# A change to a kernel

A Trainium2 kernel in Tile. Each change is traced through the code before it is run; then its result is given, and at the end why.

## The inputs

From the reference program:

~~~python
D_MODEL = 1024
BATCH = 1
SEQ = 512
DEPTH = 2
HEAD_DIM = 64
ROPE_THETA = 10000.0
NORM_EPS = 1e-6
BLOCK = 128
A_HEADS = 6
IDX_HEADS = 8
IDX_DIM = 64
TOPK_MAX = 256
B_GROUPS = ((128, 1), (512, 4), (2048, 16))
B_HEADS_PER_GROUP = 4
B_HEADS = B_HEADS_PER_GROUP * len(B_GROUPS)
C_HEADS = 8
C_KV_HEADS = 2
C_WINDOW = 128
N_BRANCHES = 3
D_FF = 4 * D_MODEL
IN_WIDTHS = (A_HEADS * HEAD_DIM, HEAD_DIM, HEAD_DIM,
             IDX_HEADS * IDX_DIM, IDX_DIM, IDX_HEADS,
             B_HEADS * HEAD_DIM, B_HEADS * HEAD_DIM, B_HEADS * HEAD_DIM,
             C_HEADS * HEAD_DIM, C_KV_HEADS * HEAD_DIM, C_KV_HEADS * HEAD_DIM,
             N_BRANCHES * D_MODEL)
IN_WIDTH = sum(IN_WIDTHS)
kernel_name = "hybrid_gated_dsa_dilated_sinkswa"
_drawn_inputs = setup_inputs
def setup_inputs(seed: int = 0) -> dict:
    key = jax.random.key(seed)
    ks = jax.random.split(key, 15)
    def normal(k, shape, scale):
        return jax.random.normal(k, shape, jnp.float32) * scale
    def gain(k, shape):
        return 1.0 + 0.05 * jax.random.normal(k, shape, jnp.float32)
    x = normal(ks[0], (BATCH, SEQ, D_MODEL), 1.0)
    positions = jnp.tile(jnp.arange(SEQ, dtype=jnp.int32)[None, :], (BATCH, 1))
    return {
        "x": x,
        "positions": positions,
        "attn_norm": gain(ks[1], (DEPTH, D_MODEL)),
        "w_in": normal(ks[2], (DEPTH, D_MODEL, IN_WIDTH), D_MODEL ** -0.5),
        "idx_k_norm": gain(ks[3], (DEPTH, IDX_DIM)),
        "sinks": normal(ks[4], (DEPTH, C_HEADS), 0.5),
        "w_a": normal(ks[5], (DEPTH, A_HEADS * HEAD_DIM, D_MODEL), (A_HEADS * HEAD_DIM) ** -0.5),
        "w_b": normal(ks[6], (DEPTH, B_HEADS_PER_GROUP * HEAD_DIM, D_MODEL), (B_HEADS_PER_GROUP * HEAD_DIM) ** -0.5),
        "w_c": normal(ks[7], (DEPTH, C_HEADS * HEAD_DIM, D_MODEL), (C_HEADS * HEAD_DIM) ** -0.5),
        "w_o": normal(ks[8], (DEPTH, D_MODEL, D_MODEL), D_MODEL ** -0.5),
        "mlp_norm": gain(ks[9], (DEPTH, D_MODEL)),
        "w_up": normal(ks[10], (DEPTH, D_MODEL, D_FF), D_MODEL ** -0.5),
        "w_down": normal(ks[11], (DEPTH, D_FF, D_MODEL), D_FF ** -0.5),
        "final_norm": gain(ks[12], (D_MODEL,)),
    }
def setup_inputs(seed=0):
    import zlib
    import numpy as np
    out = dict(_drawn_inputs(seed))
    spreads = {}
    factors = {'idx_k_norm': 3.559, 'sinks': 8.0}
    for name, (base, spread) in spreads.items():
        noise = np.random.default_rng([zlib.crc32(name.encode()), seed]).standard_normal(out[name].shape)
        drawn = base * np.exp(spread * noise) if base else spread * noise
        out[name] = __import__('jax').numpy.asarray(drawn.astype(out[name].dtype))
    for name, factor in factors.items():
        out[name] = (out[name] * factor).astype(out[name].dtype)
    return out
~~~

## The kernel

This version passes the check below. Parts that the changes do not touch are left out, as marked.

~~~python
import math
from fractions import Fraction
from contextlib import ExitStack
from itertools import chain
import numpy as np
import concourse.bacc as _bacc
import concourse.bass as bass
import concourse.tile as tile
from concourse import mybir
from concourse._compat import with_exitstack
from concourse.bass_utils import run_bass_kernel_spmd
from concourse.masks import make_identity
F32 = mybir.dt.float32
F32R = mybir.dt.float32r
BF16 = mybir.dt.bfloat16
I32 = mybir.dt.int32
AF = mybir.ActivationFunctionType
ALU = mybir.AluOpType
P = 128
T = 512
NT = 4
D = 1024
NK = 8
HD = 64
DEPTH = 2
EPS = 1e-6
NEG = -1.0e30
TAKEN = -3.0e38
TOPK = 128
SC = 0.125
OFF_A, OFF_IQ, OFF_IK = 0, 512, 1024
OFF_BQ, OFF_BK, OFF_BV = 1096, 1864, 2632
OFF_CQ, OFF_CK = 3400, 3912
OFF_G = 4168
def f32(ap):
    return ap.bitcast(F32)
class Trunk:
    def __init__(self, ctx, tc, ins, out):
        self.tc, self.nc, self.ins, self.out = tc, tc.nc, ins, out
        pool = lambda n, **kw: ctx.enter_context(tc.tile_pool(name=n, **kw))
        self.cp = pool("cp", bufs=1)
        self.sb = pool("sb", bufs=2)
        self.ps = pool("ps", bufs=2, space=bass.MemoryType.PSUM)
        self.dr = pool("dr", bufs=1, space=bass.MemoryType.DRAM)
        self.n = 0
        self.late = []
    def uid(self, s):
        self.n += 1
        return f"{s}_{self.n}"
    BUFS = dict(a=15, raw=4, hi=5, lo=5, t=6, sg=4, pt=3, lg=3, st=40, mb=3)
    def st(self, shape, tag, dt=F32, bufs=None):
        return self.sb.tile(shape, dt, tag=tag, name=self.uid(tag), bufs=bufs or self.BUFS[tag])
    def arena(self, shape, dt=F32R):
        return self.st(shape, "a", dt)
    def psum(self, shape, tag):
        return self.ps.tile(shape, F32, tag=tag, name=self.uid("ps" + tag),
                            bufs=dict(g=3, l=2, t=2, o=1)[tag])
    def make_ident(self):
        self.ident = self.cp.tile([P, P], F32, name="ident")
        make_identity(self.nc, self.ident)
    def norm_consts(self):
        self.acc1 = self.cp.tile([P, 2 * P], F32, name="acc1")
        self.mhalf = self.cp.tile([P, 1], F32, name="mhalf")
        self.nc.gpsimd.memset(self.mhalf, -0.5)
    def masks(self):
        nc, cp = self.nc, self.cp
        w = self.st([P, 4, P], "t")
        nc.gpsimd.memset(w, 0.0)
        le, gt, ge, d16 = (w[:, i, :] for i in range(4))
        tri = lambda o, pat, cm, base: nc.gpsimd.affine_select(
            out=o, in_=o, pattern=[[pat, P]], compare_op=ALU.is_ge, fill=NEG,
            base=base, channel_multiplier=cm)
        tri(le, -1, 1, 0)
        tri(gt, 1, -1, -1)
        tri(ge, 1, -1, 0)
        it = self.st([P, P], "t", I32)
# ... lines 77 to 81 left out
        self.m_le = cp.tile([P, P], BF16, name="m_le")
        nc.vector.tensor_copy(self.m_le, le)
        self.m_c = cp.tile([P, 2, P], BF16, name="m_c")
        self.m_b0 = cp.tile([P, 2, P], BF16, name="m_b0")
        self.m_b1 = cp.tile([P, 2, P], BF16, name="m_b1")
        for m, x, y in ((self.m_c, gt, le), (self.m_b0, ge, le), (self.m_b1, le, d16)):
            nc.vector.tensor_copy(m[:, 0, :], x)
            nc.vector.tensor_copy(m[:, 1, :], y)
        sel = cp.tile([4, 2, P], F32, name="sel")
# ... lines 91 to 97 left out
        self.sel = cp.tile([4, 2, P], F32R, name="selr")
        nc.vector.tensor_copy(self.sel, sel)
    def load_positions(self):
        pos = self.cp.tile([P, NT], I32, name="pos")
        self.nc.sync.dma_start(pos, self.ins["positions"].rearrange("o (b p) -> p (o b)", p=P))
        return pos
    def inverse_freqs(self):
        inv = self.cp.tile([P, 32], F32, name="inv")
        vals = (10000.0 ** (-np.arange(32) / 32)).astype(np.float32)
        for i in range(32):
            self.nc.gpsimd.memset(inv[:, i : i + 1], float(vals[i]))
        return inv
    def rope_turns(self, pos, inv):
        v = self.nc.vector
        n = NT * 32
        keep = lambda dt=F32: self.arena([P, n], dt)
        posf = self.cp.tile([P, NT], F32, name="posf")
        yield v.tensor_copy(posf, pos)
# ... lines 116 to 120 left out
        yield v.tensor_copy(whole, ang)
        parts = self.arena([P, 4, n], I32)
        yield v.tensor_scalar(parts[:, 0, :], whole, 255, None, op0=ALU.bitwise_and)
        for j in (1, 2):
            yield v.tensor_scalar(parts[:, j, :], whole, 8 * j, 255, op0=ALU.arith_shift_right, op1=ALU.bitwise_and)
        yield v.tensor_scalar(parts[:, 3, :], whole, 24, None, op0=ALU.arith_shift_right)
        pf = self.arena([P, 4, n], F32)
        yield v.tensor_copy(pf, parts)
        wf = keep()
        yield v.tensor_copy(wf, whole)
        s1, s2 = keep(), keep()
        yield v.tensor_tensor(s2, ang, wf, op=ALU.subtract)
        yield v.tensor_scalar(s2, s2, float(np.float32(1 / (2 * math.pi))), None, op0=ALU.mult)
        inv2pi = Fraction(INV_2PI_NUM, 1 << 160)
        for j in range(4):
# ... lines 136 to 138 left out
            if j == 0:
                yield v.tensor_scalar(s1, p, float(c1), None, op0=ALU.mult)
            else:
                yield v.scalar_tensor_tensor(s1, p, float(c1), s1, op0=ALU.mult, op1=ALU.add)
            yield v.scalar_tensor_tensor(s2, p, float(np.float32(float(c - c1))), s2, op0=ALU.mult, op1=ALU.add)
        near = keep()
        def turn_back(x):
            yield v.tensor_scalar(near, x, ROUND, None, op0=ALU.add)
            yield v.scalar_tensor_tensor(x, near, ROUND, x, op0=ALU.subtract, op1=ALU.subtract)
        yield from turn_back(s1)
        yield v.tensor_tensor(s1, s2, s1, op=ALU.subtract)
        yield from turn_back(s1)
        q = keep()
        yield v.tensor_scalar(near, s1, 0.25, None, op0=ALU.is_gt)
        yield v.scalar_tensor_tensor(q, s1, 0.25, near, op0=ALU.add, op1=ALU.subtract)
        self.turns = (s1, q)
    def rope_sines(self, s1, s2):
        nc, cp = self.nc, self.cp
        self.cos = cp.tile([P, NT, 64], F32, name="cos")
        self.sin = cp.tile([P, NT, 64], F32, name="sin")
        two_pi = float(np.nextafter(np.float32(2 * math.pi), np.float32(0)))
        s1v, s2v = (s.rearrange("p (b d) -> p b d", d=32) for s in (s1, s2))
        nc.scalar.activation(self.sin[:, :, 32:64], s1v, AF.Sin, scale=-two_pi)
        nc.scalar.activation(self.sin[:, :, 0:32], s1v, AF.Sin, scale=two_pi)
        for h in range(2):
            nc.scalar.activation(self.cos[:, :, h * 32 : h * 32 + 32], s2v, AF.Sin, scale=two_pi)
    def square_sum(self, h, half):
        nc = self.nc
        ss = self.st([P, 1], "st")
        junk = self.st([P, T], "sg")
        nc.scalar.activation(junk, h[:, half * T : half * T + T], AF.Square, accum_out=ss)
        if half == 0:
            nc.vector.tensor_scalar(ss, ss, D * EPS, None, op0=ALU.add)
        return ss
    def inv_rms(self, h, ss0=None):
        nc = self.nc
        ss0 = ss0 if ss0 is not None else self.square_sum(h, 0)
        ss1 = self.square_sum(h, 1)
        ms = self.st([P, 1], "st")
        nc.vector.tensor_scalar(ms, ss1, ss0, 1.0 / D, op0=ALU.add, op1=ALU.mult)
        rs = self.st([P, 1], "st")
        nc.gpsimd.tensor_tensor(rs, ms, self.mhalf, op=ALU.pow)
        return rs
    def norm(self, h, gb, ss0=None):
        nc = self.nc
        rs = self.inv_rms(h, ss0)
        yield
        for half in range(2):
            u = self.st([P, T], "t")
            s = slice(half * T, half * T + T)
            nc.vector.scalar_tensor_tensor(u, h[:, s], rs, gb[:, s], op0=ALU.mult, op1=ALU.mult)
            yield u
    def gain(self, ap):
        gb = self.arena([P, D], F32)
        self.nc.sync.dma_start(gb, ap.partition_broadcast(P))
        return gb
    def norm_T_steps(self, h, gb, tb, uT, ss0=None, late=False):
        nc = self.nc
        halves = self.norm(h, gb, ss0)
# ... lines 198 to 204 left out
        for half, ps in enumerate(pss):
            hi = uT["hi"][:, half * 4 : half * 4 + 4, tb * P : (tb + 1) * P]
            lo = uT["lo"][:, half * 4 : half * 4 + 4, tb * P : (tb + 1) * P]
            nc.scalar.copy(hi, ps)
            nc.vector.tensor_tensor(lo, ps, f32(hi), op=ALU.subtract)
        yield
    def norm_T(self, *args):
        g = self.norm_T_steps(*args, late=True)
        next(g)
        next(g)
        self.late.append(g)
    def catch_up(self):
        for g in self.late:
            run(g)
        self.late = []
    def load(self, parts, width, lo_eng=None):
        nc = self.nc
        raw = self.st([P, 1024], "raw")
        for dst, src in parts:
            nc.sync.dma_start(dst(raw), src)
        hi = self.st([P, 1024], "hi", F32R)
        lo = self.st([P, 1024], "lo", F32R)
        nc.scalar.copy(hi[:, :width], raw[:, :width])
        (lo_eng or nc.vector).tensor_tensor(lo[:, :width], raw[:, :width], f32(hi[:, :width]), op=ALU.subtract)
        return hi, lo
    def load_chunk(self, w, k0, nk, cols, pool_tiles=()):
        n = sum(c for _, c in cols)
        out = []
        for k in range(k0, k0 + nk, 2):
            parts = []
            off = 0
            for c0, c in cols:
                def dst(raw, off=off, c=c):
                    return raw[:, : 2 * n].rearrange("p (k n) -> p k n", k=2)[:, :, off : off + c]
                parts.append((dst, w[k * P : (k + 2) * P, c0 : c0 + c].rearrange("(k p) n -> p k n", p=P)))
                off += c
            hi, lo = self.load(parts, 2 * n, self.nc.gpsimd if (k - k0) // 2 in pool_tiles else None)
            for i in range(2):
                out.append((hi[:, i * n : (i + 1) * n], lo[:, i * n : (i + 1) * n]))
        return out
    def mm3(self, out, lhs, rhs, start, stop):
        nc = self.nc
        (lh, ll), (rh, rl) = lhs, rhs
        nc.tensor.matmul(out, lh, rh, start=start, stop=False)
        nc.tensor.matmul(out, lh, rl, start=False, stop=False)
        nc.tensor.matmul(out, ll, rh, start=False, stop=stop)
    def gemm_tok(self, uT, w, cols, tbs, evac, wk=None, pool_tiles=(3,)):
        n = sum(c for _, c in cols)
        wk = wk or self.load_chunk(w, 0, NK, cols, pool_tiles)
        post = None
        for tb in tbs:
            ps = self.psum([P, T], "g")
            for k in range(NK):
                lhs = tuple(uT[x][:, k, tb * P : (tb + 1) * P] for x in ("hi", "lo"))
                self.mm3(ps[:, :n], lhs, wk[k], k == 0, k == NK - 1)
            self.catch_up()
# ... lines 261 to 268 left out
    def rope(self, src, tb, nh, dup=1):
        nc = self.nc
        x = src.rearrange("p (h two d) -> p h two d", two=2, d=32)
        c = self.cos[:, tb : tb + 1, :].to_broadcast([P, nh, 64])
        s = self.sin[:, tb : tb + 1, :].rearrange("p o (two d) -> p o two d", two=2).to_broadcast([P, nh, 2, 32])
        t1 = self.st([P, T], "t")
        t2 = self.st([P, T], "t")
        v1 = t1[:, : nh * 64].rearrange("p (h d) -> p h d", d=64)
        v2 = t2[:, : nh * 64].rearrange("p (h two d) -> p h two d", two=2, d=32)
        nc.vector.tensor_tensor(v1, src.rearrange("p (h d) -> p h d", d=64), c, op=ALU.mult)
        nc.vector.tensor_tensor(v2, x[:, :, ::-1, :], s, op=ALU.mult)
        v2 = t2[:, : nh * 64].rearrange("p (h d) -> p h d", d=64)
        if dup == 1:
            self.last_dve = nc.vector.tensor_tensor(v1, v1, v2, op=ALU.add)
            return t1
        o = self.st([P, T], "t")
        ov = o[:, : nh * dup * 64].rearrange("p (h e d) -> p h e d", e=dup, d=64)
        nc.vector.tensor_tensor(
            ov, v1.unsqueeze(2).to_broadcast([P, nh, dup, 64]),
            v2.unsqueeze(2).to_broadcast([P, nh, dup, 64]), op=ALU.add)
        return o
    def transposes(self, src, n):
        ps = self.psum([P, 4, P], "t")
        for i in range(n):
            self.nc.tensor.transpose(ps[:, i, :], src[:, i * P : (i + 1) * P], self.ident)
        return ps
    def stack_q(self, roped, nh):
        nc = self.nc
        q = self.arena([P, 8, P])[:, :nh, :]
        np_ = nh // 2
        ps = self.transposes(roped, np_)
        for e in range(2):
            src = ps[e * 64 : e * 64 + 64, :np_, :]
            hi = q[0:64, e::2, :]
            nc.scalar.copy(hi, src)
            nc.vector.tensor_tensor(q[64:128, e::2, :], src, f32(hi), op=ALU.subtract)
        return q
    def dup_k(self, roped, n, tb, dst):
        nc = self.nc
        ps = self.transposes(roped, n)
        for i in range(n):
            hi = dst[i][:, 0, tb * P : (tb + 1) * P]
            nc.scalar.copy(hi, ps[:, i, :])
            nc.vector.tensor_tensor(dst[i][:, 1, tb * P : (tb + 1) * P], ps[:, i, :], f32(hi), op=ALU.subtract)
    def stack_v(self, src, dst):
        nc = self.nc
        nc.scalar.copy(dst[:, 0:64], src)
        nc.vector.tensor_tensor(dst[:, 64:128], src, f32(dst[:, 0:64]), op=ALU.subtract)
    def qk(self, out, q, k, c0, n):
        nc = self.nc
        nc.tensor.matmul(out, q, k[:, 0, c0 : c0 + n], start=True, stop=False)
        nc.tensor.matmul(out, q, k[:, 1, c0 : c0 + n], start=False, stop=True)
    def softmax(self, ps_list, masks, n, init=None, sink=None, normalize=True):
        nc = self.nc
        nh = len(ps_list)
# ... lines 324 to 326 left out
        for i, ps in enumerate(ps_list):
            li = lg[:, i * n : (i + 1) * n]
            self.last_dve = nc.vector.tensor_tensor_reduce(
                out=li, in0=ps, in1=masks[i], scale=-SC, scalar=init[i] if init else 3.0e38,
                op0=ALU.add, op1=ALU.min, accum_out=nm[:, i : i + 1])
        for i in range(nh):
# ... lines 333 to 339 left out
        if normalize:
            rd = self.st([P, 4], "st")
            nc.vector.reciprocal(rd[:, :nh], den[:, :nh])
            for i in range(nh):
                li = lg[:, i * n : (i + 1) * n]
                if i % 2:
                    nc.scalar.mul(li, li, rd[:, i : i + 1])
                else:
                    nc.vector.tensor_scalar(li, li, rd[:, i : i + 1], None, op0=ALU.mult)
        return lg, nm, den
    def split_pt(self, ps, n):
        nc = self.nc
        pt = self.st([P, 2, T], "pt", F32R)
        nc.scalar.copy(pt[:, 0, :n], ps)
        self.last_dve = nc.vector.tensor_tensor(pt[:, 1, :n], ps, f32(pt[:, 0, :n]), op=ALU.subtract)
        return pt
    def av_shared(self, pts, vs, n):
        nc = self.nc
        ps = self.psum([P, T], "o")
        for i, (pt, v) in enumerate(zip(pts, vs)):
            nc.tensor.matmul(ps[:, :n], v, pt[:, 0, :n], start=i == 0, stop=False)
            nc.tensor.matmul(ps[:, :n], v, pt[:, 1, :n], start=False, stop=i == len(pts) - 1)
        return ps
    def put_o(self, ps, heads, qb, oT):
        nc = self.nc
        n = len(heads) * P
        t = self.st([P, T], "t")
        nc.scalar.copy(t[0:64, :n], ps[64:128, :n])
        for i, hd in enumerate(heads):
            o = oT(hd // 2)[(hd % 2) * 64 : (hd % 2) * 64 + 64, qb * P : (qb + 1) * P]
            nc.vector.tensor_tensor(o, ps[0:64, i * P : (i + 1) * P], t[0:64, i * P : (i + 1) * P], op=ALU.add)
    def idx_project(self, uT, w, wk=None):
        self.iq = {}
        def ev(tb, ps):
            r = self.rope(ps, tb, 8)
            def post():
                self.iq[tb] = self.stack_q(r, 8)
            return post
        yield from self.gemm_tok(uT, w, [(OFF_IQ, 512)], range(1, NT), ev, wk)
    def small_project(self, uT, w, l):
        nc = self.nc
        self.ikd = self.arena([P, 2, T])
        self.ckd = [self.arena([P, 2, T]) for _ in range(2)]
        self.cv = self.arena([P, NT, 2, P])
        self.iw = {}
        def ev(tb, ps):
            sq = self.st([P, 64], "st64", bufs=4)
            ss = self.st([P, 1], "st")
            nc.scalar.activation(sq, ps[:, 0:64], AF.Square, accum_out=ss)
            ms = self.st([P, 1], "st")
            nc.vector.tensor_scalar(ms, ss, 1.0 / HD, EPS, op0=ALU.mult, op1=ALU.add)
            rs = self.st([P, 1], "st")
            nc.gpsimd.tensor_tensor(rs, ms, self.mhalf, op=ALU.pow)
            ikn = self.st([P, 64], "st64", bufs=4)
            nc.vector.scalar_tensor_tensor(ikn, ps[:, 0:64], rs, self.ikg[l], op0=ALU.mult, op1=ALU.mult)
            iw = self.st([P, 8], "iw", bufs=8)
            nc.vector.tensor_scalar(iw, ps[:, 64:72], float(np.float32(8 ** -0.5)), None, op0=ALU.mult)
            self.iw[tb] = iw
            ck = self.rope(ps[:, 72:200], tb, 2, dup=2)
            for g in range(2):
                self.stack_v(ps[:, 200 + 64 * g : 264 + 64 * g], self.cv[:, tb, g, :])
            ik = self.rope(ikn, tb, 1, dup=2)
            def post():
                self.dup_k(ck, 2, tb, self.ckd)
                self.dup_k(ik, 1, tb, [self.ikd])
            return post
        yield from self.gemm_tok(uT, w, [(OFF_IK, 72), (OFF_CK, 256)], (1, 2, 3, 0), ev)
    def idx_score(self):
        nc = self.nc
        self.score = {}
        acc = self.arena([P, D], F32)
        accs = {3: acc[:, 0:T], 2: acc[:, T : T + 3 * P], 1: self.acc1}
        for qb in (3, 2, 1):
            n = (qb + 1) * P
            acc = accs[qb]
            for h in range(8):
# ... lines 416 to 420 left out
                if h == 0:
                    nc.vector.tensor_scalar(acc[:, :n], rel[:, :n], wcol, None, op0=ALU.mult)
                else:
                    nc.vector.scalar_tensor_tensor(acc[:, :n], rel[:, :n], wcol, acc[:, :n], op0=ALU.mult, op1=ALU.add)
                yield
# ... lines 426 to 445 left out
    def a_project(self, uT, w):
        self.aq = {}
        self.akd = self.arena([P, 2, T])
        self.av = self.arena([P, NT, P])
        def ev(tb, ps):
            self.stack_v(ps[:, 448:512], self.av[:, tb, :])
            r = self.rope(ps[:, :448], tb, 7)
            k2 = self.st([P, T], "t")
            self.nc.vector.tensor_copy(
                k2[:, :P].rearrange("p (e d) -> p e d", e=2),
                r[:, 384:448].unsqueeze(1).to_broadcast([P, 2, 64]))
            def post():
                self.dup_k(k2, 1, tb, [self.akd])
                self.aq[tb] = self.stack_q(r, 6)
            return post
        yield from self.gemm_tok(uT, w, [(OFF_A, 512)], range(NT), ev)
    def a_attend(self):
        nc = self.nc
        self.oA = [self.arena([P, 2, T], F32), self.arena([P, 2, T], F32)]
        oT = lambda p: self.oA[p // 2][:, p % 2, :]
        def unit(qb, h0):
            n = (qb + 1) * P
            lgs, pts = [], []
            def logits():
                for hs in ((h0, h0 + 1), (h0 + 2,)):
                    pss = []
                    for h in hs:
                        ps = self.psum([P, T], "l")
                        self.qk(ps[:, :n], self.aq[qb][:, h, :], self.akd, 0, n)
                        pss.append(ps[:, :n])
                    lg, _, _ = self.softmax(pss, [self.mask_a[qb][:, :n]] * len(hs), n)
                    lgs.extend(lg[:, i * n : (i + 1) * n] for i in range(len(hs)))
            def transpose():
                for sb in range(qb + 1):
                    ps = self.psum([P, 4, P], "t")
                    for i in range(3):
                        nc.tensor.transpose(ps[:, i, :], lgs[i][:, sb * P : (sb + 1) * P], self.ident)
                    pts.append(self.split_pt(ps.rearrange("p h q -> p (h q)")[:, : 3 * P], 3 * P))
            def values():
                ps = self.av_shared(pts, [self.av[:, sb, :] for sb in range(qb + 1)], 3 * P)
                self.put_o(ps, [h0, h0 + 1, h0 + 2], qb, oT)
            return logits, transpose, values
        yield from pipeline([unit(qb, h0) for qb in range(NT) for h0 in (0, 3)])
    def c_project(self, uT, w):
        self.cq = {}
        def ev(tb, ps):
            r = self.rope(ps, tb, 8)
            def post():
                self.cq[tb] = self.stack_q(r, 8)
            return post
        yield from self.gemm_tok(uT, w, [(OFF_CQ, 512)], range(NT), ev, None, ())
    def c_attend(self, l):
        nc = self.nc
        nc.gpsimd.tensor_scalar(self.nsink[l], self.sink[l], -1.0, None, op0=ALU.mult)
        self.oC = [self.arena([P, 2, T], F32), self.arena([P, 2, T], F32)]
        def unit(qb, g):
            b0 = max(qb - 1, 0)
            nb = qb - b0 + 1
            n = nb * P
            mask = self.m_c.rearrange("p b c -> p (b c)")[:, 2 * P - n :]
            lgs, pts = [], []
            def logits():
                pss = []
                for i in range(4):
                    if i % 2 == 0:
                        ps = self.psum([P, T], "l")
                    o = ps[:, (i % 2) * 256 : (i % 2) * 256 + n]
                    self.qk(o, self.cq[qb][:, 4 * g + i, :], self.ckd[g], b0 * P, n)
                    pss.append(o)
                lg, _, _ = self.softmax(
                    pss, [mask] * 4, n,
                    init=[self.nsink[l][:, 4 * g + i : 4 * g + i + 1] for i in range(4)],
                    sink=self.sink[l][:, 4 * g : 4 * g + 4])
                lgs.append(lg)
            def transpose():
                for sb in range(nb):
                    ps = self.psum([P, 4, P], "t")
                    for i in range(4):
                        nc.tensor.transpose(ps[:, i, :], lgs[0][:, i * n + sb * P : i * n + (sb + 1) * P], self.ident)
                    pts.append(self.split_pt(ps.rearrange("p h q -> p (h q)"), T))
            def values():
                ps = self.av_shared(pts, [self.cv[:, b0 + sb, g, :] for sb in range(nb)], T)
                t = self.st([P, T], "t")
                nc.scalar.copy(t[0:64, :], ps[64:128, :])
                half = lambda x, e: x.rearrange("p (j e q) -> p j e q", e=2, q=P)[:, :, e, :]
                for e in range(2):
                    o = self.oC[g][e * 64 : e * 64 + 64, :, qb * P : (qb + 1) * P]
                    nc.vector.tensor_tensor(o, half(ps[0:64, :], e), half(t[0:64, :], e), op=ALU.add)
            return logits, rest, transpose, values
        yield from pipeline([unit(qb, g) for qb in range(NT) for g in range(2)])
    def b_alloc(self):
        self.stat_n = self.st([P, 2, NT, 4], "bst", bufs=6)
        self.stat_c = self.st([P, 2, NT, 4], "bst", bufs=6)
    def b_project(self, uT, w, pr):
        nc = self.nc
        res = {}
        for which, off in (("v", OFF_BV), ("q", OFF_BQ), ("k", OFF_BK)):
            cols = [(off + g * 256 + pr * P, P) for g in range(3)]
            if which != "v":
                full = self.arena([P, 2, T])
                both = [self.arena([P, 2, T]) for _ in range(2)]
                res[which] = [[full[:, e, :] for e in range(2)]] + [[both[e][:, g, :] for e in range(2)] for g in range(2)]
                if which == "q":
                    lo0, lo12 = self.arena([P, 2, T])[:, 0, :], self.arena([P, 2, T])
                    res["ql"] = [lo0, lo12[:, 0, :], lo12[:, 1, :]]
                def ev(tb, ps, which=which, full=full, both=both):
                    r = self.rope(ps[:, :384], tb, 6)
                    s = slice(tb * P, (tb + 1) * P)
                    classes = lambda t: t.rearrange("p g (r j) -> p g r j", r=4)[:, :, :, tb * 32 : tb * 32 + 32]
                    def post():
                        pt = self.transposes(r, 3)
                        src = pt[:, 0, :], pt[:, 1:3, :].rearrange("p g (j r) -> p g r j", r=4)
                        for e in range(2):
                            own, other = slice(e * 64, e * 64 + 64), slice(64 - e * 64, 128 - e * 64)
                            for x, dst in zip(src, (full[:, e, s], classes(both[e]))):
                                nc.scalar.copy(dst[own], x[own])
                            if which == "q":
                                for x, dst in zip(src, (full[:, e, s], classes(both[e]))):
                                    nc.scalar.copy(dst[other], x[own])
                            low = (lo0[own, s], classes(lo12)[own]) if which == "q" else (full[other, e, s], classes(both[e])[other])
                            for x, dst, lo in zip(src, (full[:, e, s], classes(both[e])), low):
                                nc.vector.tensor_tensor(lo, x[own], f32(dst[own]), op=ALU.subtract)
                    return post
            else:
                v0 = self.arena([P, 2, NT, P])
                raw = self.arena([P, NT, 256], F32)
                res["v0"] = v0
                def ev(tb, ps, v0=v0, raw=raw):
                    nc.scalar.copy(v0[:, 0, tb, :], ps[:, 0:P])
                    nc.vector.tensor_tensor(v0[:, 1, tb, :], ps[:, 0:P], f32(v0[:, 0, tb, :]), op=ALU.subtract)
                    t = self.st([P, T], "t")
                    nc.scalar.copy(t[:, :256], ps[:, P:384])
                    nc.sync.dma_start(raw[tb * 32 : tb * 32 + 32, :, :], t[:, :256])
            yield from self.gemm_tok(uT, w, cols, range(NT), ev)
            if which == "v":
                vh = self.arena([P, NT, 256])
                vl = self.arena([P, NT, 256])
                nc.scalar.copy(vh, raw)
                nc.vector.tensor_tensor(vl, raw, f32(vh), op=ALU.subtract)
                res["v1"] = (vh, vl)
        self.b[pr] = res
    def b_attend(self, pr):
        nc = self.nc
        r = self.b[pr]
        ob = self.arena([P, 2, T], F32)
        o0, o1 = ob[:, 0, :], ob[:, 1, :]
        self.ob[pr] = (o0, o1)
        def unit(e, kind, b2, po):
            j = 2 * pr + e
            ep = slice(e * 64, e * 64 + 64)
            def qk(out, g, qs, ks):
                nc.tensor.matmul(out, r["q"][g][e][:, qs], r["k"][g][e][:, ks], start=True, stop=False)
                nc.tensor.matmul(out, r["ql"][g][ep, qs], r["k"][g][e][ep, ks], start=False, stop=True)
            st = self.stat_n if kind == 0 else self.stat_c
            bs = (2 * b2, 2 * b2 + 1)
            nbs = [min(b, 1) + 1 if kind == 0 else 2 for b in bs]
            blocks = [(i, x) for i in range(2) for x in range(nbs[i])]
            tiles = {}
            def logits():
                pss, masks = [], []
                ps = self.psum([P, T], "l")
                for i, b in enumerate(bs):
                    s = slice(b * P, (b + 1) * P)
                    n = nbs[i] * P
                    o = ps[:, i * 256 : i * 256 + n]
                    if kind == 0:
                        qk(o, 0, s, slice((b + 1) * P - n, (b + 1) * P))
                    else:
                        for g in (1, 2):
                            qk(o[:, (g - 1) * P : g * P], g, s, s)
                    m = self.m_b0 if kind == 0 else self.m_b1
                    pss.append(o)
                    masks.append(m.rearrange("p b c -> p (b c)")[:, 256 - n :])
                lg = tiles["lg"] = self.st([P, 1024], "lg")
                for i, b in enumerate(bs):
                    self.last_dve = nc.vector.tensor_tensor_reduce(
                        out=lg[:, i * 256 : i * 256 + nbs[i] * P], in0=pss[i], in1=masks[i], scale=-SC,
                        scalar=3.0e38, op0=ALU.add, op1=ALU.min, accum_out=st[:, 0, b, j : j + 1])
                for i, b in enumerate(bs):
                    li = lg[:, i * 256 : i * 256 + nbs[i] * P]
                    nc.scalar.activation(li, li, AF.Exp, bias=st[:, 0, b, j : j + 1], scale=-1.0,
                                         accum_out=st[:, 1, b, j : j + 1])
            def transpose():
                pt = self.psum([P, 4, P], "t")
                for c, (i, x) in enumerate(blocks):
                    a = i * 256 + x * P
                    nc.tensor.transpose(pt[:, c, :], tiles["lg"][:, a : a + P], self.ident)
                n = len(blocks) * P
                tiles["pt"] = self.split_pt(pt.rearrange("p h q -> p (h q)")[:, :n], n)
            def values():
                if b2 == 0:
                    po.append(self.psum([P, T], "o"))
                for c, (i, x) in enumerate(blocks):
                    b = bs[i]
                    if kind == 0:
                        v = tuple(r["v0"][:, y, b - nbs[i] + 1 + x, e * 64 : e * 64 + 64] for y in (0, 1))
                    else:
                        v = tuple(vv[:, b, x * P + e * 64 : x * P + e * 64 + 64] for vv in r["v1"])
                    rhs = tuple(tiles["pt"][:, y, c * P : (c + 1) * P] for y in (0, 1))
                    self.mm3(po[0][0:64, b * P : (b + 1) * P], v, rhs, x == 0, x == nbs[i] - 1)
                if b2 == 1:
                    nc.scalar.copy((o0, o1)[kind][ep, :], po[0][0:64, :])
            return logits, transpose, values
        units = []
        for e in range(2):
            for kind in range(2):
                po = []
                units += [unit(e, kind, b2, po) for b2 in range(2)]
        yield from pipeline(units)
    def b_merge(self):
        nc = self.nc
        v = nc.vector
        cn = self.st([P, 2, NT, 4], "bst", bufs=6)
        for b in range(NT):
            src = self.stat_c[b * 32 : b * 32 + 32, :, :, :].rearrange("p s r j -> p r s j")
            t = self.st([32, NT, 2, 4], "bt", bufs=4)
            v.tensor_copy(t, src)
            nc.sync.dma_start(cn[:, :, b, :], t)
        nm0, d0 = self.stat_n[:, 0], self.stat_n[:, 1]
        nm1, d1 = cn[:, 0], cn[:, 1]
        s16 = lambda: self.st([P, NT, 4], "s16", bufs=12)
        nM = s16()
        v.tensor_tensor(nM, nm0, nm1, op=ALU.min)
        es = []
        for nm in (nm0, nm1):
            e = s16()
            v.tensor_tensor(e, nM, nm, op=ALU.subtract)
            nc.scalar.activation(e, e, AF.Exp)
            es.append(e)
        a, b_ = s16(), s16()
        v.tensor_tensor(a, es[0], d0, op=ALU.mult)
        v.tensor_tensor(b_, es[1], d1, op=ALU.mult)
        v.tensor_tensor(a, a, b_, op=ALU.add)
        rd = s16()
        v.reciprocal(rd, a)
        rows = []
        for e in es:
            v.tensor_tensor(e, e, rd, op=ALU.mult)
        yield
        for e in es:
            ps = self.psum([P, 4, P], "t")
            for b in range(NT):
                nc.tensor.transpose(ps[0:4, b, :], e[:, b, :], self.ident)
            w = self.st([P, 2, T], "pt", F32R)[0:4]
            pf = ps.rearrange("p b q -> p (b q)")[0:4, :]
            nc.scalar.copy(w[:, 0, :], pf)
            v.tensor_tensor(w[:, 1, :], pf, f32(w[:, 0, :]), op=ALU.subtract)
            rows.append(w)
        yield
        self.oB = self.arena([P, 2, T], F32)
        for pr in range(2):
            o0, o1 = self.ob[pr]
            bc = []
            for w in rows:
                ps = self.psum([P, T], "l")
                nc.tensor.matmul(ps, self.sel[:, pr, :], w[:, 0, :], start=True, stop=False)
                nc.tensor.matmul(ps, self.sel[:, pr, :], w[:, 1, :], start=False, stop=True)
                bc.append(ps)
            t = self.st([P, T], "t")
            v.tensor_tensor(t, o0, bc[0], op=ALU.mult)
            t2 = self.st([P, T], "t")
            v.tensor_tensor(t2.rearrange("p (j r) -> p j r", r=4),
                            bc[1].rearrange("p (j r) -> p j r", r=4),
                            o1.rearrange("p (r j) -> p j r", r=4), op=ALU.mult)
            v.tensor_tensor(self.oB[:, pr, :], t, t2, op=ALU.add)
            yield
    def split_o(self):
        nc = self.nc
        out = []
        for t, n in ((self.oA[0], 2), (self.oA[1], 1), (self.oB, 2), (self.oC[0], 2), (self.oC[1], 2)):
            for i in range(n):
                s = self.arena([P, 2, T])
                nc.scalar.copy(s[:, 0, :], t[:, i, :])
                nc.vector.tensor_tensor(s[:, 1, :], t[:, i, :], f32(s[:, 0, :]), op=ALU.subtract)
                out.append((s[:, 0, :], s[:, 1, :]))
        self.os = (out[0:3], out[3:5], out[5:9])
    def gates(self, uT, w, f, sgs):
        nc = self.nc
        wk = self.load_chunk(w, 0, NK, [(OFF_G + i * D + f * P, P) for i in range(3)], (0, 1, 2, 3))
        for i in range(3):
            ps = self.psum([P, T], "g")
            for k in range(NK):
                lhs = tuple(x[:, i * P : (i + 1) * P] for x in wk[k])
                self.mm3(ps, lhs, (uT["hi"][:, k, :], uT["lo"][:, k, :]), k == 0, k == NK - 1)
                if k == 3:
                    yield
            sg = self.st([P, T], "sg")
            nc.scalar.activation(sg, ps, AF.Tanh, scale=0.5)
            d = self.dr.tile([P, T], F32, name=self.uid("sgd"))
            nc.sync.dma_start(d, sg)
            sgs.append(d)
            yield
    def branches(self, l, f, sgs):
# ... lines 739 to 747 left out
        for d in sgd:
            t = self.st([P, T], "sg")
            nc.sync.dma_start(t, d)
            sgs.append(t)
        for i, (ws, a, os_) in enumerate(((h1, 0, self.os[0]), (h1, 3, self.os[1]), (h2, 0, self.os[2]))):
            ps = self.psum([P, T], "g")
# ... lines 754 to 757 left out
            if i:
                nc.vector.tensor_tensor(sgs[0], sgs[0], sgs[i], op=ALU.add)
        m = self.arena([P, 2, T])
        nc.scalar.activation(m[:, 0, :], sgs[0], AF.Copy, scale=0.5)
        nc.vector.scalar_tensor_tensor(m[:, 1, :], sgs[0], 0.5, f32(m[:, 0, :]), op0=ALU.mult, op1=ALU.subtract)
        self.m.append((m[:, 0, :], m[:, 1, :]))
        yield
    def out_project(self, l, done):
        nc = self.nc
        ss = {}
        for c in range(2):
            wk = self.load_chunk(self.ins["w_o"][l], 0, NK, [(c * T, T)])
            for tb in range(NT):
# ... lines 771 to 777 left out
                if c == 0:
                    ss[tb] = self.square_sum(self.h[tb], 0)
                else:
                    done(tb, ss[tb])
                yield
    def mlp(self, l, uT, done):
        nc = self.nc
        acts, ss = {}, {}
        def finish(i, ps):
            r = self.st([P, T], "t")
            nc.scalar.activation(r, ps, AF.Relu)
            nc.scalar.activation(r, r, AF.Square)
            a = self.arena([P, 2, T])
            nc.scalar.copy(a[:, 0, :], r)
            nc.vector.tensor_tensor(a[:, 1, :], r, f32(a[:, 0, :]), op=ALU.subtract)
            acts[i] = (a[:, 0, :], a[:, 1, :])
        def up_part(wk, i, ps, s):
            for k in range(NK):
                lhs = tuple(x[:, i * P : (i + 1) * P] for x in wk[k])
                self.mm3(ps[:, s], lhs, (uT["hi"][:, k, s], uT["lo"][:, k, s]), k == 0, k == NK - 1)
        def up(c):
            wk = self.load_chunk(self.ins["w_up"][l], 0, NK, [(c * T, T)])
# ... lines 800 to 815 left out
        def down(qd):
            for c in range(2):
                wk = self.load_chunk(self.ins["w_down"][l], qd * NK, NK, [(c * T, T)])
                for tb in (1, 2, 3, 0):
# ... lines 820 to 826 left out
                    if qd == 3:
                        if c == 0:
                            ss[tb] = self.square_sum(self.h[tb], 0)
                        else:
                            done(tb, ss[tb])
                    yield
# ... lines 833 to 836 left out
    def new_uT(self):
        return {x: self.sb.tile([P, NK, T], F32R, tag="uT" + x, name=self.uid("uT"), bufs=1) for x in ("hi", "lo")}
    def params(self):
        nc, cp = self.nc, self.cp
        self.ikg, self.sink, self.nsink = [], [], []
        for l in range(DEPTH):
            g = cp.tile([P, 64], F32, name=f"ikg{l}")
            nc.sync.dma_start(g, self.ins["idx_k_norm"][l].partition_broadcast(P))
            s = cp.tile([P, 8], F32, name=f"sink{l}")
            nc.sync.dma_start(s, self.ins["sinks"][l].partition_broadcast(P))
            ns = cp.tile([P, 8], F32, name=f"nsink{l}")
            self.ikg.append(g)
            self.sink.append(s)
            self.nsink.append(ns)
def run(gen):
    for _ in gen:
        pass
def rest():
    pass
def pipeline(units):
    depth = len(units[0])
    for r in range(len(units) + depth - 1):
        for s in reversed(range(depth)):
            if 0 <= r - s < len(units):
                units[r - s][s]()
        yield
def draw(gen, n):
    for _ in range(n):
        next(gen, None)
def merge(*streams):
    order = sorted(((i + 0.5) / n, j) for j, (_, n) in enumerate(streams) for i in range(n))
    for _, j in order:
        next(streams[j][0], None)
def build(tr):
# ... lines 871 to 873 left out
    order = (1, 2, 3, 0)
    hs = {tb: tr.arena([P, D], F32) for tb in order}
    cols = [(OFF_IQ, 512)]
    ET = mybir.EngineType
    with tr.tc.manual_schedule(engines={ET.SP, ET.Activation, ET.DVE}):
        inv = tr.inverse_freqs()
        nc.sync.dma_start(hs[1], x[0, P : 2 * P, :])
        pos = tr.load_positions()
        gb = tr.gain(ins["attn_norm"][0])
        tr.make_ident()
        tr.norm_consts()
        turns = tr.rope_turns(pos, inv)
        steps = {tb: tr.norm_T_steps(hs[tb], gb, tb, uT) for tb in order}
        def angle(n):
            for _ in range(n):
                next(turns, None)
        load = lambda k, pool=(): tr.load_chunk(ins["w_in"][0], k, 2, cols, pool)
        xload = lambda tb: nc.sync.dma_start(hs[tb], x[0, tb * P : tb * P + P, :])
        angle(8)
        next(steps[1])
        angle(2)
        wk = load(0, (0,))
        xload(2)
        next(steps[1])
        angle(1)
        next(steps[1])
        wk += load(2)
        xload(3)
        next(steps[2])
        wk += load(4, (0,))
        next(steps[2])
        next(steps[3])
        angle(6)
        next(steps[2])
        xload(0)
        angle(2)
        angle(7)
        run(turns)
        wk += load(6)
        next(steps[3])
        next(steps[0])
        tr.rope_sines(*tr.turns)
        next(steps[3])
        next(steps[0])
        next(steps[0])
        tr.params()
    hd = [x[0, tb * P : (tb + 1) * P, :] for tb in range(NT)]
    for l in range(DEPTH):
        w = ins["w_in"][l]
        tr.b, tr.ob, tr.m = {}, {}, []
        tr.b_alloc()
        sgs = [[] for _ in range(NK)]
        gt = chain(*[tr.gates(uT, w, f, sgs[f]) for f in range(NK)])
        run(tr.idx_project(uT, w, wk if l == 0 else None))
        sp, cp = tr.small_project(uT, w, l), tr.c_project(uT, w)
        draw(sp, NT)
        if l == 0:
            tr.masks()
        draw(cp, 1)
        run(sp)
        merge((tr.idx_score(), 28), (cp, 5))
        tk = tr.topk()
        ca = tr.c_attend(l)
        draw(gt, 1)
        merge((ca, 11), (gt, 11))
        bp = tr.b_project(uT, w, 0)
        draw(bp, 1)
        run(ca)
        merge((bp, 15), (tk, 14))
        ba, bp = tr.b_attend(0), tr.b_project(uT, w, 1)
        merge((ba, 10), (gt, 12), (tk, 12))
        draw(bp, 1)
        run(ba)
        merge((bp, 15), (tk, 14))
        ba, ap = tr.b_attend(1), tr.a_project(uT, w)
        merge((ba, 10), (gt, 12), (tk, 12))
        draw(ap, 1)
        run(ba)
        run(tk)
        merge((ap, 5), (tr.b_merge(), 5))
        merge((tr.a_attend(), 11), (gt, 12))
        run(gt)
        tr.split_o()
        for f in range(NK):
            run(tr.branches(l, f, sgs[f]))
        gb = tr.gain(ins["mlp_norm"][l])
        uT = tr.new_uT()
        tr.h = []
        for tb in range(NT):
            h = tr.arena([P, D], F32)
            nc.sync.dma_start(h, hd[tb])
            tr.h.append(h)
        run(tr.out_project(l, lambda tb, ss: tr.norm_T(tr.h[tb], gb, tb, uT, ss)))
        if l + 1 < DEPTH:
            gb2 = tr.gain(ins["attn_norm"][l + 1])
            uT2 = tr.new_uT()
            hd = [tr.dr.tile([P, D], F32, name=f"h_{l}_{tb}") for tb in range(NT)]
            def done(tb, ss):
                tr.norm_T(tr.h[tb], gb2, tb, uT2, ss)
                nc.sync.dma_start(hd[tb], tr.h[tb])
        else:
            gb2 = tr.gain(ins["final_norm"])
            uT2 = None
            def done(tb, ss):
                h, o = tr.h[tb], tr.out[0, tb * P : (tb + 1) * P, :]
                u = [tr.st([P, T], "t") for _ in range(2)]
                nc.vector.tensor_tensor(u[0], h[:, :T], gb2[:, :T], op=ALU.mult)
                rs = tr.inv_rms(h, ss)
                nc.scalar.mul(u[0], u[0], rs)
                nc.vector.scalar_tensor_tensor(u[1], h[:, T:], rs, gb2[:, T:], op0=ALU.mult, op1=ALU.mult)
                for half in range(2):
                    nc.sync.dma_start(o[:, half * T : half * T + T], u[half])
        run(tr.mlp(l, uT, done))
        uT = uT2
ROUND = 1.5 * 2.0 ** 23
INV_2PI_NUM = 232605209918111709774537830547806037080859518310
@with_exitstack
def tile_trunk(ctx: ExitStack, tc: tile.TileContext, *args):
    ins = dict(zip(_INS, args[:-1]))
    build(Trunk(ctx, tc, ins, args[-1]))
_INS = ["x", "positions", "attn_norm", "w_in", "idx_k_norm", "sinks", "w_a", "w_b", "w_c", "w_o",
        "mlp_norm", "w_up", "w_down", "final_norm"]
_OUT = (1, T, D)
def kernel(**inputs):
    nc = _bacc.Bacc("TRN2", target_bir_lowering=False, num_devices=1)
    arrays, args = {}, []
    for name in _INS:
        a = np.ascontiguousarray(inputs[name])
        arrays[f"in_{name}_dram"] = a
        args.append(nc.dram_tensor(f"in_{name}_dram", a.shape, mybir.dt.from_np(a.dtype), kind="ExternalInput").ap())
    out = nc.dram_tensor("out_0_dram", _OUT, F32, kind="ExternalOutput").ap()
    with tile.TileContext(nc) as tc:
        tile_trunk(tc, *args, out)
    if not nc.is_finalized():
        nc.finalize()
    r = run_bass_kernel_spmd(nc, [arrays], core_ids=[0])
    return r.results[0]["out_0_dram"]
~~~

## The check

Each version is built for the chip and then run in the instruction-level simulator with its race detector on. The run must end, and the outputs must be finite and agree with the reference within bounds. A version can fail by a data race, a semaphore race, a deadlock, NaN or inf, wrong values, a read of memory that it has not written, or a refusal by the build. The simulator fills memory that was never written with NaN and refuses most reads of bytes that still belong to an earlier tile. Tile gives a tile its slot at its first write; tiles of one tag take their slots in the order in which the code first writes them, while other ready work may be reordered; a deadlock over slots is found when the kernel is built.

## Change 1, to the kernel above

~~~diff
--- before.py
+++ after.py
@@ -533,6 +533,15 @@
                     nc.vector.tensor_tensor(o, half(ps[0:64, :], e), half(t[0:64, :], e), op=ALU.add)
             return logits, rest, transpose, values
         yield from pipeline([unit(qb, g) for qb in range(NT) for g in range(2)])
+        self.oCd = []
+        for g in range(2):
+            d = self.dr.tile([P, 2, T], F32, name=self.uid("oCd"))
+            nc.sync.dma_start(d, self.oC[g])
+            self.oCd.append(d)
+    def c_reload(self):
+        self.oC = [self.arena([P, 2, T], F32) for _ in range(2)]
+        for g in range(2):
+            self.nc.sync.dma_start(self.oC[g], self.oCd[g])
     def b_alloc(self):
         self.stat_n = self.st([P, 2, NT, 4], "bst", bufs=6)
         self.stat_c = self.st([P, 2, NT, 4], "bst", bufs=6)
@@ -546,8 +555,9 @@
                 both = [self.arena([P, 2, T]) for _ in range(2)]
                 res[which] = [[full[:, e, :] for e in range(2)]] + [[both[e][:, g, :] for e in range(2)] for g in range(2)]
                 if which == "q":
-                    lo0, lo12 = self.arena([P, 2, T])[:, 0, :], self.arena([P, 2, T])
-                    res["ql"] = [lo0, lo12[:, 0, :], lo12[:, 1, :]]
+                    lfull = self.arena([P, 2, T])
+                    lboth = [self.arena([P, 2, T]) for _ in range(2)]
+                    res["ql"] = [[lfull[:, e, :] for e in range(2)]] + [[lboth[e][:, g, :] for e in range(2)] for g in range(2)]
                 def ev(tb, ps, which=which, full=full, both=both):
                     r = self.rope(ps[:, :384], tb, 6)
                     s = slice(tb * P, (tb + 1) * P)
@@ -562,9 +572,15 @@
                             if which == "q":
                                 for x, dst in zip(src, (full[:, e, s], classes(both[e]))):
                                     nc.scalar.copy(dst[other], x[own])
-                            low = (lo0[own, s], classes(lo12)[own]) if which == "q" else (full[other, e, s], classes(both[e])[other])
+                            if which == "q":
+                                low = lfull[:, e, s], classes(lboth[e])
+                            else:
+                                low = full[:, e, s], classes(both[e])
                             for x, dst, lo in zip(src, (full[:, e, s], classes(both[e])), low):
-                                nc.vector.tensor_tensor(lo, x[own], f32(dst[own]), op=ALU.subtract)
+                                at = own if which == "q" else other
+                                nc.vector.tensor_tensor(lo[at], x[own], f32(dst[own]), op=ALU.subtract)
+                                if which == "q":
+                                    nc.scalar.copy(lo[other], f32(lo[own]))
                     return post
             else:
                 v0 = self.arena([P, 2, NT, P])
@@ -595,7 +611,7 @@
             ep = slice(e * 64, e * 64 + 64)
             def qk(out, g, qs, ks):
                 nc.tensor.matmul(out, r["q"][g][e][:, qs], r["k"][g][e][:, ks], start=True, stop=False)
-                nc.tensor.matmul(out, r["ql"][g][ep, qs], r["k"][g][e][ep, ks], start=False, stop=True)
+                nc.tensor.matmul(out, r["ql"][g][e][:, qs], r["k"][g][e][:, ks], start=False, stop=True)
             st = self.stat_n if kind == 0 else self.stat_c
             bs = (2 * b2, 2 * b2 + 1)
             nbs = [min(b, 1) + 1 if kind == 0 else 2 for b in bs]
@@ -951,7 +967,10 @@
         run(ba)
         run(tk)
         merge((ap, 5), (tr.b_merge(), 5))
-        merge((tr.a_attend(), 11), (gt, 12))
+        aa = tr.a_attend()
+        merge((aa, 5), (gt, 6))
+        tr.c_reload()
+        merge((aa, 6), (gt, 6))
         run(gt)
         tr.split_o()
         for f in range(NK):
~~~

### Trace

1. Hunks in order.
 - `c_attend` tail: two DRAM tiles `oCd_N`, [P,2,T] F32 (4 KiB a partition row, 512 KiB each), and two SP DMAs out of `oC[g]`.
 - `c_reload`: two new tiles of tag "a", filled by SP DMA from `oCd`.
 - `b_project` allocation: `lo0`, `lo12` (2 arenas) become `lfull`, `lboth[0..1]` (3 arenas), and `res["ql"]` is now indexed by [g][e].
 - `post`: the low part goes to `lo[at]`, and for q a ScalarE copy fills `lo[other]` from `lo[own]`.
 - `b_attend.qk`: the second matmul takes all 128 partitions.
 - `build`: a_attend is split 5 + 6 with gates 6 + 6, and `c_reload` sits between.

2. When does the spill run? `pipeline` in c_attend has 8 units of depth 4, so 8 + 4 - 1 = 11 yields. `merge((ca, 11), (gt, 11))` stops at the 11th yield, after the last round. `draw(bp, 1)` follows, then `run(ca)` resumes past `yield from` and issues the stores. Every value unit has been issued by then.

3. Are all bytes of `oC[g]` written before the store? The writes are `self.oC[g][e * 64 : e * 64 + 64, :, qb * P : (qb + 1) * P]` for e in 0,1 and qb in 0..3, with both j. That covers 128 partitions x 2 x 512, so the full tile is written. Tile orders the DMA after those DVE adds.

4. Do the DRAM tiles collide in a pool with bufs=1? The page on Tile gives a default tag by variable name, and the variable here is `d`, as in `gates`. `gates` keeps 24 such tiles alive until `branches`, in a pool with bufs=1. That could not build if they shared one slot, so they do not. `uid("oCd")` is unique over both g and both layers.

5. Store then load through DRAM: the Trainium skill ("DMA: Bandwidth & Descriptors") says two DMAs on one queue are not ordered in their data, and that the reader must wait on the first one's completion semaphore. Here `d` is a Tile tile, written by `dma_start(d, self.oC[g])` and read by `dma_start(self.oC[g], self.oCd[g])`. Tile tracks that RAW and emits the wait. The race question closes on that tracked tile. The new `oC` slots similarly wait for the release of whatever held them.

6. The q low values, first trip: tb=0, e=0, own = 0:64, other = 64:128, at = own. `tensor_tensor(lo[0:64], x[0:64], f32(dst[0:64]))` writes qlo at partitions 0-63 of `lfull[:, 0, 0:128]`. Then `nc.scalar.copy(lo[other], f32(lo[own]))` writes 64-127. For the other element of the zip, `classes(lboth[0])` is [P, 2, 4, 32]; x is `p g r j` with the same counts, and columns 0:32 of each class are written. Last trip: tb=3, e=1, own = 64:128, other = 0:64, columns 384:512 or 96:128 of each class. Four tbs cover 512 columns in both layouts, for both e. Every byte the wide matmul reads is therefore written.

7. Does the closure pick up wrong tiles? `lfull` and `lboth` are not default arguments. The k pass does not rebind them, and each `b_project` call has its own frame. `which`, `full` and `both` stay bound by default arguments.

8. The k branch: `full[:, e, s][other]` is the same region as `full[other, e, s]`, and `classes(both[e])[other]` is unchanged. There is no copy for k.

9. Legality. The DVE subtract has one PSUM input and one SBUF input. The copy is ScalarE SBUF to SBUF, starts at 0 or 64, with equal shapes. Its 4-D view is the same kind as `dst[own]`. The output dtype is F32R, so the matmul's operand is written as F32R. The values are already rounded, so the copy keeps them. The copy reads what DVE just wrote; Tile tracks that cross-engine dependency.

10. Arithmetic. q holds hi in both halves; k holds hi in own and lo in other. The first matmul gives qhi·khi + qhi·klo. The second formerly gave qlo·khi on 64 partitions; now it gives qlo·khi + qlo·klo. The extra term is the true remainder of the product, so the result moves nearer to the exact one. Start and stop flags and the PSUM columns are unchanged. `r["ql"][g][e][:, qs]` is [128,128], matching `r["k"][g][e][:, ks]` on partitions.

11. Slots of tag "a" (15). Could the third low arena cause a deadlock? Printed tiles only, counting `acc` as live throughout since topk is left out:
 - b_attend(0): acc 1, v0/vh/vl 3, q 3 + low 3, k 3, ob 1 = 14. Before: acc 1, oC 2, v 3, q 5, k 3, ob 1 = 15.
 - b_attend(1): one more ob, so 15. Before: 16, which the old code met by waiting for `acc`.
 - b_project(0) start, before `run(ca)`: cq 4, ckd 2, cv 1, acc 1, oC 2, v0 and raw 2 = 12.
 The two spilled tiles free two slots, against one added. The release of `oC` needs only its store, which depends on c_attend and DRAM, not on any b tile. No cycle forms.

12. The middle point of a_attend: oA 2, aq 4, akd 1, av 1, oB 1 = 9, plus the reloaded oC 2 = 11. Even with ob 2 and acc still unreleased it is 14. Leftover b tiles drain without needing a new arena behind the reload: `oB` is first written in b_merge, and `oA` tiles by rounds 2 and 3, within the first 5 draws. Order of first writes is oA, then oC.

13. Counts. a_attend has 8 + 3 - 1 = 10 yields; 5 + 6 = 11 nexts finish it. Gates give 8 x 6 = 48 yields; 1 + 11 + 12 + 12 + 6 + 6 = 48. The generator is not dropped, since `aa` is the same object in both merges.

14. split_o reads `self.oC[0]` and `[1]`, now bound to the reloaded tiles. c_attend's closures have ended, so the rebinding changes no pending write. At split_o: oA 2 + oB 1 + oC 2 + outputs 9 = 14, as before. In layer 1, `c_attend` rebinds `oC` and `oCd` afresh.

15. PSUM tags and SBUF tags other than "a" gain nothing. The ql matmul moves from a 64-row to a 128-row operand on the same output, so the pair now shares one row position and PE order covers the accumulation.

16. Weighing: no fault was found. The riskiest new access is the reload of `oC` through DRAM under a full arena; it is closed by the tracked DRAM tile and by the count of 11 to 14 of 15 slots. The remaining uncertainty is arena use in the unseen topk lines, but during both b_attend phases the printed total is one lower than in the passing code. The forecast is that the version passes.

Verdict before the run: it passes the check (chance of passing: 88 in 100).

### Result

The version passed the check. It also gave the right result on a Trainium2 chip.

## Why change 1 passed

A near version deadlocked:

~~~text
DeadlockException: Deadlock detected!
Tile a_651_3353 (needed by I-3458, InstTensorCopy from kernel.py::562) is waiting for a slot of tag 'a' of pool 'sb' (bufs=15); all of that tag's slots are held by a_179_814, a_258_1138, a_259_1139, a_506_2450, a_583_2932, a_608_3095, a_609_3096, a_610_3099, a_611_3100, a_612_3101, a_613_3102, a_614_3103, a_615_3104, a_649_3351, a_650_3352.
Tile pst_681_3539 (needed by I-3540, InstMatmult from kernel.py::293) is waiting for a slot of tag 't' of pool 'ps' (bufs=2); all of that tag's slots are held by pst_671_3449, pst_676_3494.
[cut]
~~~

From that version to this one:

~~~diff
--- before.py
+++ after.py
@@ -534,4 +534,13 @@
             return logits, rest, transpose, values
         yield from pipeline([unit(qb, g) for qb in range(NT) for g in range(2)])
+        self.oCd = []
+        for g in range(2):
+            d = self.dr.tile([P, 2, T], F32, name=self.uid("oCd"))
+            nc.sync.dma_start(d, self.oC[g])
+            self.oCd.append(d)
+    def c_reload(self):
+        self.oC = [self.arena([P, 2, T], F32) for _ in range(2)]
+        for g in range(2):
+            self.nc.sync.dma_start(self.oC[g], self.oCd[g])
     def b_alloc(self):
         self.stat_n = self.st([P, 2, NT, 4], "bst", bufs=6)
@@ -959,5 +968,8 @@
         run(tk)
         merge((ap, 5), (tr.b_merge(), 5))
-        merge((tr.a_attend(), 11), (gt, 12))
+        aa = tr.a_attend()
+        merge((aa, 5), (gt, 6))
+        tr.c_reload()
+        merge((aa, 6), (gt, 6))
         run(gt)
         tr.split_o()
~~~

The easiest place to break was the 15 slots of tag 'a' during `b_project(1)`, because the change gives the q low part three arenas instead of two.

At the k pass the live tiles are `acc` 1, `ob` of pair 0 1, v0/vh/vl 3, q 6 and k 3: 14 slots. With `oC` resident the total is 16.

The near version's message fits that count. Likely a_179 is `acc`, a_258 and a_259 are `oC`, a_506 is the first `ob` and a_583 is v0. a_608 and a_609 are vh and vl, a_610 to a_615 the six q tiles, and a_649 and a_650 two k tiles. The waiting a_651 is then the third k tile, first written by `nc.scalar.copy(dst[own], x[own])`. The message gives the slots and holders, not these roles.

In this version `nc.sync.dma_start(d, self.oC[g])` is the last reader of the old `oC`, so both slots come free before pair 1. `c_reload` takes two new ones only in `a_attend`, where the printed tiles make 11, or 14 with `ob` and `acc` counted. The deciding rule, from the message and the statement of the check, is that a first write waits until one of the tag's 15 slots is free. Tile orders the reload behind the store through the tracked DRAM tile.

The trace in hindsight. The forecast was right. 

Step 11 decided it: two slots freed against one added. It counted both attend phases (14 and 15) but not the k pass of `b_project(1)`, where the near version stopped. The same tiles give 14 there, against 16 with `oC` resident.

Its remark that the old code met 16 "by waiting for `acc`" rests on the left-out `topk` lines. The passing build shows that the need was met, not how. Step 12's assumption that leftover b tiles drain is settled by the build. The chip run gave the right result, which bears out the store and reload.

To carry over. When a change adds a tile to a nearly full tag, count the live tiles at every first write of the later phases, projections as well as attention. Check that the last reader of a spilled tile comes before the peak and that its reload comes after.
